# A change to a kernel

A Trainium2 kernel in raw Bass. Each change is traced through the code before it is run; then its result is given, and at the end why.

## The inputs

From the reference program:

~~~python
D_MODEL = 1024
BATCH = 1
SEQ = 256
DEPTH = 4
CHUNK = 64
QBLOCK = 128
ROPE_THETA = 10000.0
EPS = 1e-6
N_MIXERS = 3
N_A = (DEPTH + 2) // 3
N_B = (DEPTH + 1) // 3
N_C = DEPTH // 3
A_WIDTH = D_MODEL
CONV_WIDTH = 3
B_HEADS = 16
B_HEAD_DIM = 64
B_WIDTH = B_HEADS * B_HEAD_DIM
IDX_HEADS = 8
IDX_DIM = 64
IDX_ROPE_DIM = 32
TOPK_MAX = 256
B_IN_COLS = 4 * B_WIDTH + IDX_HEADS * IDX_DIM + IDX_DIM + IDX_HEADS
C_HEADS = 16
C_Q_LORA = 384
C_KV_LORA = 256
C_NOPE = 64
C_ROPE = 32
C_V = 64
C_QK = C_NOPE + C_ROPE
C_WIDTH = C_HEADS * C_V
C_IN_COLS = C_Q_LORA + C_KV_LORA + C_ROPE + C_WIDTH
DEPTH_2 = 2
N_MIXERS_2 = 2
EXPAND = 2
D_INNER = EXPAND * D_MODEL
POOL_WINDOWS = (2, 4, 8, 16)
N_POOL_GROUPS = len(POOL_WINDOWS)
POOL_GROUP_DIM = D_INNER // N_POOL_GROUPS
SB_HEADS = 16
SB_QK_DIM = 64
SB_V_DIM = D_INNER // SB_HEADS
SB_QK_WIDTH = SB_HEADS * SB_QK_DIM
Q_BLOCK = 128
RMS_EPS = 1e-6
N_POOL_LAYERS = (DEPTH_2 + 1) // 2
N_SB_LAYERS = DEPTH_2 // 2
def setup_inputs(seed=0):
    out = dict(first_inputs(seed))
    for name, value in second_inputs(seed + 1).items():
        if name != "x":
            out[name + "_2"] = value
    return out
def setup_inputs(seed=0):
    import zlib
    import numpy as np
    out = dict(_drawn_inputs(seed))
    spreads = {}
    factors = {'b_norm': 2.781,
     'b_q_norm': 8.0,
     'b_k_norm': 8.0,
     'c_norm': 8.0,
     'c_q_lat_norm': 8.0,
     'c_kv_lat_norm': 8.0,
     'c_q_norm': 8.0,
     'c_k_norm': 8.0,
     'norm_g_2': 4.042,
     'pool_scale_2': 7.192,
     'norm_f_2': 2.712}
    for name, (base, spread) in spreads.items():
        noise = np.random.default_rng([zlib.crc32(name.encode()), seed]).standard_normal(out[name].shape)
        drawn = base * np.exp(spread * noise) if base else spread * noise
        out[name] = __import__('jax').numpy.asarray(drawn.astype(out[name].dtype))
    for name, factor in factors.items():
        out[name] = (out[name] * factor).astype(out[name].dtype)
    return out
~~~

## The kernel

This version passes the check below. Parts that the changes do not touch are left out, as marked.

~~~python
from contextlib import ExitStack
import numpy as np
import concourse.bass as bass
from concourse import mybir
F32 = mybir.dt.float32
F32R = mybir.dt.float32r
I32 = mybir.dt.int32
ACT = mybir.ActivationFunctionType
ALU = mybir.AluOpType
ds = bass.ds
P = 128
D = 1024
T = 256
NK = D // P
NT = T // P
SLOT = 4096
# ... lines 17 to 26 left out
A0, B0, C0, A1, P0, S0, END = 0, 10, 22, 32, 42, 58, 74
# ... lines 28 to 46 left out
class Chain:
    def __init__(self, eng, sem):
        self.eng, self.sem, self.n, self.reg, self.per = eng, sem, 0, None, 0
    def value(self):
        return self.n if self.reg is None else self.reg * self.per + self.n
    def link(self, ins):
        self.n += 1
        ins.then_inc(self.sem, 1)
        self.eng.wait_ge(self.sem, self.value())
    def enter(self, reg, first, per):
        self.reg, self.per, self.n, self.start = reg, per, self.n - first * per, self.n
    def leave(self, trips):
        self.reg, self.n = None, self.start + trips * self.per
def build(nc, a, out):
    ctx = ExitStack()
    with ctx:
        base = [16512]
        def at(name, shape, dt, offset):
            return nc.alloc_sbuf_tensor_at(name, shape, dt, offset=offset)
        def put(name, shape, dt=F32):
            n = int(np.prod(shape[1:])) * 4
            offset = base[0]
            base[0] = (offset + n + 31) // 32 * 32
            return at(name, shape, dt, offset)
        raw = [put(f"raw{i}", [P, SLOT]) for i in range(2)]
        whi = [put(f"whi{i}", [P, SLOT], F32R) for i in range(2)]
        wlo = [put(f"wlo{i}", [P, SLOT], F32R) for i in range(2)]
        xT = put("xT", [P, NK, T])
        xh_at = base[0]
# ... lines 76 to 79 stand in the diff
        sqy = at("sqy", [P, 2 * NK, T], F32, yh_at)
        arena_at = base[0]
        arena = put("arena", [P, 48, T])
        tile_bytes = 4 * T
        y2h = at("y2h", [P, NK, T], F32R, arena_at)
        y2l = at("y2l", [P, NK, T], F32R, arena_at + 8 * tile_bytes)
        ySh = at("ySh", [P, NK, T], F32R, arena_at + 32 * tile_bytes)
        ySl = [at(f"ySl{i}", [P, 4, T], F32R, arena_at + 8 * i * tile_bytes) for i in range(2)]
        pad = [at(f"pad{i}", [P, 4, T + 16], F32, arena_at + (16 + 5 * i) * tile_bytes) for i in range(3)]
        ph = at("ph", [P, 4, T], F32R, arena_at + 31 * tile_bytes)
        pl = at("pl", [P, 4, T], F32R, arena_at + 35 * tile_bytes)
        raw_third = at("raw_third", [P, SLOT], F32, arena_at + 32 * tile_bytes)
        upad = at("upad", [P, T + 2], F32, arena_at + 18 * tile_bytes)
        xrow = at("xrow", [P, NT, D], F32, arena_at)
# ... lines 94 to 120 left out
        c_tab = put("c_tab", [P, 2, 2, NT, 32])
        hf = put("hf", [P, 3, 2, NT * HEADS])
        nf = put("nf", [P, NT * HEADS])
        mask = put("mask", [P, W384])
        pick = put("pick", [P, W384])
        r = put("r", [P, T])
        r2 = put("r2", [P, T])
        rT = put("rT", [P, 8])
        wi = put("wi", [P, NT, 8])
        top8 = put("top8", [P, 8])
        stat = put("stat", [P, 4, 4])
        work_at = base[0]
# ... lines 133 to 139 stand in the diff
        ytmp = put("ytmp", [P, T])
        tz = put("tz", [P, 2, T])
        assert base[0] <= 229344, base[0]
        acc = ctx.enter_context(nc.psum_tensor("acc", [P, 4, 512], F32))
        aux = ctx.enter_context(nc.psum_tensor("aux", [P, 4, 512], F32))
        sems = {}
        def sem(name):
            if name not in sems:
                sems[name] = ctx.enter_context(nc.semaphore(name))
            return sems[name]
        landed = [sem("landed0"), sem("landed1")]
        hi_ready, lo_ready = sem("hi_ready"), sem("lo_ready")
        unit_done = sem("unit_done")
        block = ctx.enter_context(nc.Block())
        def acc_tile(s, n):
            return acc[:, 2 * s + n // 2, (n % 2) * T:(n % 2) * T + T]
# ... lines 156 to 166 left out
        def over_heads(ap):
            return ap.rearrange("p (h d) -> p h d", h=1).broadcast_to([P, 8, ap.shape[1]])
# ... lines 169 to 211 left out
        for i, (kind, g) in enumerate(POOL_UNITS):
# ... lines 213 to 222 left out
            k, c = unit_shape(u)
            return (k + 1) // 2 * c, k * c
        def quarters(u, halves):
            return {step: tuple((u, 2 * half + n) for n in range(2)) for half, step in enumerate(halves)}
        SPARSE_SPLITS = {**quarters(B0 + 9, (0, 1)), **quarters(B0 + 10, (2, 3)), **quarters(B0 + 11, (5, 6))}
# ... lines 228 to 233 stand in the diff
        def free_slot(eng, u):
            eng.wait_ge(lo_ready, 2 * u - 2)
        @block.sync
        def _(sp):
            def load(u, pieces):
                if u >= 2:
                    free_slot(sp, u)
                for dst, src in pieces:
                    sp.dma_start(dst, src).then_inc(landed[u % 2], 16)
# ... lines 243 to 254 left out
            def conv_layer(u0, j):
# ... lines 256 to 264 left out
                def step(b, f, guard):
                    dst = slot(b, 8, 512)
                    if guard is not None:
                        sp.wait_ge(lo_ready, guard)
                    for s in range(4):
                        sp.dma_start(dst[:, :, s * P:s * P + P], src[s][:, :, ds(f * P, P)])\
                            .then_inc(landed[b], 16)
# ... lines 272 to 289 left out
            for half in range(2):
                c = slice(512 * half, 512 * half + 512)
                for t in range(NT):
                    sp.dma_start(xrow[:, t, c], a["x"][0, t * P:(t + 1) * P, c]).then_inc(sem(f"x_in{half}"), 16)
# ... lines 294 to 322 left out
            sp.wait_ge(unit_done, S0 + 12)
# ... lines 324 to 330 left out
        def _(act):
            me = Chain(act, sem("act_chain"))
            A = nc.scalar.activation
            def small_inputs(first):
# ... lines 335 to 345 left out
                for dst, src in others:
                    act.dma_start(dst, src).then_inc(sem("grow_in"), 16)
# ... lines 348 to 354 left out
            def first_quarter(u, q):
                c = slice(1024 * q, 1024 * q + 1024)
                act.wait_ge(sem(f"first_in{q}" if u == 0 else f"second_in{q}"), 32)
                A(whi[u][:, c], raw[u][:, c], ACT.Copy).then_inc(sem("first_hi") if q % 2 == 0 else hi_ready, 1)
            def split_half(b, lo, hi, third=False):
                A(whi[b][:, lo:hi], (raw_third if third else raw[b])[:, lo:hi], ACT.Copy).then_inc(hi_ready, 1)
            def split_quarter(u, q):
                if q == 0:
                    act.wait_ge(landed[u % 2], 64 * (u // 2))
                    act.wait_ge(unit_done, u - 1)
                c = half_cut(u)[1] // 4
# ... lines 366 to 371 stand in the diff
                    act.wait_ge(landed[u % 2], 64 * (u // 2))
                    if u >= 2:
                        act.wait_ge(unit_done, u - 1)
                    split_half(u % 2, 0, cut)
                if 1 in part:
                    split_half(u % 2, cut, end)
            def renorm(m, gain):
                if gain is not None:
                    for n in range(NK):
                        act.wait_ge(sem("x_ready"), 4 * m + n // 2 + 1)
                        A(xh[:, n, :], xT[:, n, :], ACT.Copy, scale=G[:, gain + n:gain + n + 1])\
# ... lines 383 to 385 left out
                for n in range(2):
                    act.wait_ge(sem("x_ready"), 4 * m + 2 * n + 2)
                    A(arena[:, 4 * n:4 * n + 4, :], xT[:, 4 * n:4 * n + 4, :], ACT.Square)\
# ... lines 389 to 393 left out
                    A(rT[:, 4:6], rT[:, 2:4], ACT.Exp, scale=-0.5).then_inc(sem("sd_ready"), 1)
                    return
                A(rT[:, 2:4], rT[:, 0:2], ACT.Sqrt).then_inc(sem("sd_ready"), 1)
            def y_high(count, dst, src):
                act.wait_ge(sem("y_ready"), count)
# ... lines 399 to 423 stand in the diff
            for q in range(4):
                first_quarter(1, q)
            act.wait_ge(sem("angle_ready"), 2)
            for s in range(2):
                A(trig[:, s, :, :], work[:, 2 + s, 0:96].rearrange("p (t c) -> p t c", t=NT), ACT.Sin)\
                    .then_inc(sem("trig_ready"), 1)
            root(0)
            conv_layer(A0, 0)
# ... lines 432 to 434 left out
            def first_half(u):
                act.wait_ge(landed[u % 2], 64 * (u // 2))
                act.wait_ge(unit_done, u - 1)
                for q in range(2):
                    c = slice(1024 * q, 1024 * q + 1024)
                    A(whi[u % 2][:, c], raw[u % 2][:, c], ACT.Copy).then_inc(hi_ready if q else sem("quarter_hi"), 1)
            act.wait_ge(unit_done, B0 + 1)
            for t in range(NT):
                A(raw_slot(t), acc[:, t, :], ACT.Copy).then_inc(sem("tok_raw"), 1)
            first_half(B0 + 2)
            root(1, log=True)
            def token_raw(e):
                act.wait_ge(unit_done, TOKEN_UNITS[e] + 1)
# ... lines 448 to 470 left out
            act.wait_ge(unit_done, B0 + 2)
            A(kif[:, :], acc[0:72, 2, 0:T], ACT.Copy).then_inc(sem("ki_flat"), 1)
# ... lines 473 to 480 left out
            A(arena[:, 36, :], aux[:, 0, 0:T], ACT.Copy).then_inc(sem("ki_out"), 1)
# ... lines 482 to 512 left out
            def values(v, u, n, s):
                act.wait_ge(unit_done, u + 1)
# ... lines 515 to 520 left out
            def silu(t, n, count):
                act.wait_ge(sem("z_raw"), count)
                A(arena[:, t:t + n, :], arena[:, t:t + n, :], ACT.Silu).then_inc(sem("z_ready"), 1)
            tanhs = [0]
            def half_tanh(t, count):
# ... lines 526 to 529 left out
                A(tz[:, :, :], arena[:, t:t + 2, :], ACT.Tanh).then_inc(sem("tanh_ready"), 1)
# ... lines 531 to 567 left out
            def turn_copy(i):
                act.wait_ge(sem("head_turned"), i + 1)
                dst, gain = turn_out(i)
                A(dst, heads96(turn_bank(i)), ACT.Copy, scale=G[0:96, gain:gain + 1]).then_inc(sem("turn_out_a"), 1)
            def log_root(src, dst, wait, count, signal):
                act.wait_ge(sem(wait), count)
                me.link(A(dst, src, ACT.Ln))
                A(dst, dst, ACT.Exp, scale=-0.5).then_inc(sem(signal), 1)
# ... lines 576 to 584 left out
            act.wait_ge(unit_done, C0 + 2)
# ... lines 586 to 593 left out
            A(lat[:, 0, 0:336], acc[:, 2, 0:336], ACT.Copy, scale=lfac[:, 2:3]).then_inc(sem("lat_a"), 1)
# ... lines 595 to 601 left out
            for c in range(4):
# ... lines 603 to 606 left out
                A(kfull[2 * (c // 2)][:, h:h + 4, 0:64], src[:, :, 0:64], ACT.Copy).then_inc(sem("k_raw_a"), 1)
                A(vC[:, 0, 256 * c:256 * c + 256].rearrange("p (h d) -> p h d", d=64), src[:, :, 64:128], ACT.Copy)\
                    .then_inc(sem("kv_out_a"), 1)
                for t in range(NT):
                    e = 2 * c + t
                    act.wait_ge(sem("k_raw_v" if t else "k_raw_a"), c + 1)
                    if e >= 4:
                        act.wait_ge(sem("k_summed"), e - 3)
# ... lines 615 to 619 left out
            for c in range(4):
# ... lines 621 to 624 left out
                A(qraw[2 * g][:, h:h + 4, :], src, ACT.Copy).then_inc(sem("q_out_a"), 1)
                for t in range(NT):
# ... lines 627 to 629 left out
                    A(work[:, 4 + t, :].rearrange("p (h d) -> p h d", d=96), qraw[2 * g + t][:, h:h + 4, :], ACT.Square)\
                        .then_inc(sem("q_squared"), 1)
# ... lines 632 to 644 left out
            split_quarter(C0 + 7, 0)
            turn_copy(10)
            split_quarter(C0 + 7, 1)
# ... lines 648 to 651 left out
            split(A1 + 1)
            root(3)
            conv_layer(A1, 3)
            nc.scalar.preload_act_table_set("natural_log_exp_and_others")
            renorm(4, G_N2)
# ... lines 657 to 678 stand in the diff
            renorm(5, G_N2 + 8)
            split(S0 + 1)
            root(5)
            split(S0 + 2)
            split(S0 + 3)
# ... lines 684 to 689 left out
            for i in range(HEADS + 1):
                if i in FILLED:
                    kind, n = FILLERS[FILLED.index(i)]
# ... lines 693 to 731 left out
        def _(dve):
# ... lines 733 to 735 left out
            def split_half(b, lo, hi, third=False):
                TT(wlo[b][:, lo:hi], (raw_third if third else raw[b])[:, lo:hi], whi[b][:, lo:hi].bitcast(F32),
                   ALU.subtract).then_inc(lo_ready, 1)
            def first_quarter(u, q):
                c = slice(1024 * q, 1024 * q + 1024)
                if q % 2 == 0:
                    dve.wait_ge(sem("first_hi"), 2 * u + q // 2 + 1)
                else:
                    dve.wait_ge(hi_ready, 2 * u + q // 2 + 1)
# ... lines 745 to 757 stand in the diff
                    dve.wait_ge(hi_ready, 2 * u + 1)
                    split_half(u % 2, 0, cut)
                if 1 in part:
                    dve.wait_ge(hi_ready, 2 * u + 2)
                    split_half(u % 2, cut, end)
            def renorm(m, gain):
                for c in range(5):
                    if c < 4:
# ... lines 766 to 769 left out
                        elif m:
                            dve.wait_ge(unit_done, (A0, B0, C0, A1, P0, S0, END)[m])
                        dst = xT[:, 2 * c:2 * c + 2, :]
                        src = (acc[:, 2 + c, :] if c < 2 else aux[:, c - 2, :]) if m in (2, 3, 6) else aux[:, c, :]
                        src = src.rearrange("p (n t) -> p n t", n=2)
                        if m == 0:
                            V.tensor_copy(dst, src).then_inc(sem("x_ready"), 1)
                        else:
                            TT(dst, src, dst, ALU.add).then_inc(sem("x_ready"), 1)
# ... lines 779 to 786 left out
            def token_squares(m):
# ... lines 788 to 790 left out
                TT(arena[:, 0, :], arena[:, 0, :], arena[:, 1, :], ALU.add).then_inc(sem("sq_sum"), 1)
# ... lines 792 to 795 left out
            def factor(m, square=False, spread=True, log=False):
                dve.wait_ge(sem("ssq_done"), m + 1)
                TS(rT[:, 0:2], aux[:, 0, 0:2], 1.0 / D, EPS, ALU.mult, ALU.add).then_inc(sem("ms_ready"), 1)
# ... lines 799 to 813 left out
            def take(u, t, name, scale=None, s=None, space=acc):
                dve.wait_ge(unit_done, u + 1)
                for c in range(2):
                    src, dst = two(space[:, 2 * (u % 2 if s is None else s) + c, :]), arena[:, t + 2 * c:t + 2 * c + 2, :]
# ... lines 818 to 823 left out
            me.link(V.tensor_copy(G[:, 0:16], acc[:, 3, 0:16]))
# ... lines 825 to 829 left out
            V.tensor_copy(G[:, 16:G_COLS], aux[:, 2, 16:G_COLS]).then_inc(sem("g_ready"), 1)
            dve.wait_ge(sem("g_ready"), 1)
            factor(0, square=True)
            def conv_layer(u0, j2, k):
                cgS, u0t, zr, bgr, sz, c1, g, yA = (arena[:, n, :] for n in (10, 11, 12, 13, 14, 15, 16, 17))
# ... lines 835 to 864 stand in the diff
            split(B0 + 1)
            def mean_square(m):
                dve.wait_ge(sem("ssq_done"), m + 1)
                TS(rT[:, 0:2], aux[:, 0, 0:2], 1.0 / D, EPS, ALU.mult, ALU.add).then_inc(sem("ms_ready"), 1)
            def first_half(u):
                for q in range(2):
                    c = slice(1024 * q, 1024 * q + 1024)
                    if q == 0:
                        dve.wait_ge(sem("quarter_hi"), 1)
                    else:
                        dve.wait_ge(hi_ready, 2 * u + 1)
                    TT(wlo[u % 2][:, c], raw[u % 2][:, c], whi[u % 2][:, c].bitcast(F32), ALU.subtract)\
                        .then_inc(lo_ready if q else sem("quarter_lo"), 1)
# ... lines 878 to 883 left out
            def token_turn(e):
                for j in (2 * e, 2 * e + 1):
# ... lines 886 to 891 left out
                    sin = idx_tab[:, 1, t, :] if e == 0 else qk_tab[:, 1 - e % 2, 1, t, :]
# ... lines 893 to 905 left out
            def half_mean(g):
                dve.wait_ge(sem("square_used"), 4 * g + 4)
                TS(half_heads(0, g), half_heads(0, g), 1 / 64, EPS, ALU.mult, ALU.add).then_inc(sem("hmB_ready"), 1)
# ... lines 909 to 1049 left out
            def turn_copy(i):
                dve.wait_ge(sem("head_turned"), i + 1)
                dst, gain = turn_out(i)
                TS(dst, heads96(turn_bank(i)), G[0:96, gain:gain + 1], None, ALU.mult).then_inc(sem("turn_out_v"), 1)
            def latent_low(n):
                gain = G_KVL + n - 3 if n >= 3 else G_QL + n
                STT(yl[:, n, :], aux_tile(n - 3) if n >= 3 else acc_tile(1, n), G[:, gain:gain + 1],
                    yh[:, n, :].bitcast(F32), ALU.mult, ALU.subtract).then_inc(sem("latl_ready"), 1)
# ... lines 1058 to 1068 left out
            TS(lms[:, :], lms[:, :], EPS, None, ALU.add).then_inc(sem("lat_ms"), 1)
# ... lines 1070 to 1079 left out
            TS(lat[:, 1, 0:336], acc[:, 3, 0:336], lfac[:, 3:4], None, ALU.mult).then_inc(sem("lat_v"), 1)
# ... lines 1081 to 1101 left out
            for c in range(4):
# ... lines 1103 to 1111 left out
                for t in range(NT):
                    e = 2 * c + t
                    dve.wait_ge(sem("k_squared"), e + 1)
                    V.tensor_reduce(hf[:, 0, 1, HEADS * t + 4 * c:HEADS * t + 4 * c + 4],
                                    k_square(e).rearrange("p (h d) -> p h d", d=64), mybir.AxisListType.X, ALU.add)\
                        .then_inc(sem("k_summed"), 1)
                if c % 2:
                    g = c // 2
                    dve.wait_ge(sem("k_summed"), 4 * g + 4)
# ... lines 1121 to 1125 left out
            for c in range(4):
# ... lines 1127 to 1134 left out
                for t in range(NT):
                    dve.wait_ge(sem("q_squared"), 2 * c + t + 1)
                    V.tensor_reduce(hf[:, 0, 0, HEADS * t + 4 * c:HEADS * t + 4 * c + 4],
                                    work[:, 4 + t, :].rearrange("p (h d) -> p h d", d=96), mybir.AxisListType.X, ALU.add)\
                        .then_inc(sem("q_summed"), 1)
                if c % 2:
                    dve.wait_ge(sem("q_summed"), 4 * g + 4)
                    TS(c_heads(0, 0, g), c_heads(0, 0, g), 1 / 96, EPS, ALU.mult, ALU.add).then_inc(sem("q_ms"), 1)
                if c == 1:
                    split(C0 + 6)
                if c == 2:
                    turn_copy(1)
# ... lines 1147 to 1154 stand in the diff
            renorm(3, G_A + 8)
            split(A1 + 1)
            factor(3, square=True)
            conv_layer(A1, 1, 1)
            gate_n[0] = 32
# ... lines 1160 to 1167 left out
            def pool_y_low(g):
                dve.wait_ge(sem("yh_ready"), 32 + g + 1)
# ... lines 1170 to 1173 left out
            for i, (kind, g) in enumerate(POOL_UNITS):
                dve.wait_ge(unit_done, P0 + i + 1)
                psum = [two(acc[:, 2 * (i % 2) + c, :]) for c in range(2)]
                if kind == "x":
                    if g:
                        dve.wait_ge(sem("pooled"), g)
# ... lines 1180 to 1218 left out
            for i in range(HEADS + 3):
                if 1 <= i <= HEADS:
# ... lines 1221 to 1223 left out
                    STT(l, work[:, h % 2, :], 0.0, l, ALU.max, ALU.add).then_inc(sem("sp_ready"), 1)
                if i in FILLED:
                    kind, n = FILLERS[FILLED.index(i)]
                    if kind == "z":
                        take(S0 + 6 + FILLED.index(i), 32 + 4 * n, "z_raw", s=1)
                if i < HEADS:
# ... lines 1230 to 1232 left out
                    TT(work[:, i % 2, :], aux[:, i % 2, 0:W384], mask[:, :], ALU.add).then_inc(sem("zs_ready"), 1)
# ... lines 1234 to 1242 left out
                if i >= 3:
# ... lines 1244 to 1247 left out
                    TT(ytmp[:, :], acc[:, h % 2, 0:T], arena[:, 32 + h, :], ALU.mult).then_inc(sem("y_ready"), 1)
# ... lines 1249 to 1264 left out
            STT(rT[:, 0:2], lss[:, 4:6], 1.0 / D, lss[:, 6:8], ALU.mult, ALU.add).then_inc(sem("ms_ready"), 1)
# ... lines 1266 to 1275 left out
        def _(pool):
# ... lines 1277 to 1288 left out
            def y_low(dst, src, high):
                yl_n[0] += 1
                pool.wait_ge(sem("yh_ready"), yl_n[0])
                TT(dst, src, high.bitcast(F32), ALU.subtract).then_inc(sem("yl_ready"), 1)
            def conv_layer(k):
                cgS, u0t, zr, bgr, sz, c1, g, yA = (arena[:, n, :] for n in (10, 11, 12, 13, 14, 15, 16, 17))
# ... lines 1295 to 1300 left out
                with pool.Fori(0, 8) as j:
                    pool.wait_ge(sem("u0_ready"), j + (8 * k + 1))
                    TT(upad[:, 2:T + 2], u0t, r2[:, :], ALU.mult).then_inc(sem("u_ready"), 1)
                    pool.wait_ge(sem("acc_free"), j + (8 * k + 1))
                    pool.wait_ge(sem("sz_ready"), j + (8 * k + 1))
                    TT(g, bgr, sz, ALU.mult).then_inc(sem("gate_ready"), 1)
                    pool.wait_ge(sem("yh_ready"), j + (y0 + 1))
# ... lines 1308 to 1327 left out
            def token_squares(m):
# ... lines 1329 to 1331 left out
                TT(arena[:, 0, :], arena[:, 0, :], arena[:, 1, :], ALU.add).then_inc(sem("sq_sum"), 1)
# ... lines 1333 to 1349 left out
            for half in range(2):
                c = slice(16 * half, 16 * half + 16)
                nc.gpsimd.tensor_copy(idx_tab[:, 0, :, c], cosI).then_inc(sem("tab_ready"), 1)
                TS(idx_tab[:, 1, :, c], sinI, 1.0 if half else -1.0, None, ALU.mult).then_inc(sem("tab_ready"), 1)
# ... lines 1354 to 1363 left out
            def token_rope(j):
# ... lines 1365 to 1367 left out
                if e == 0:
                    raw, turn = raw[:, :, 0:32], turn[:, :, 0:32]
                    cos = idx_tab[:, 0, t, :]
                else:
                    cos = qk_tab[:, 1 - e % 2, 0, t, :]
# ... lines 1373 to 1384 left out
            def y_parts(hi, lo):
                pool.wait_ge(sem("y_ready"), yl_n[0] + 1)
                nc.gpsimd.tensor_copy(hi, ytmp[:, :]).then_inc(sem("yh_ready"), 1)
# ... lines 1388 to 1396 left out
            sin = c_tab[:, 1, 1, :, :]
            TT(krt[:, :, 0:16], krs[:, :, 16:32], sin[:, :, 0:16], ALU.mult)
            me.link(TT(krt[:, :, 16:32], krs[:, :, 0:16], sin[:, :, 16:32], ALU.mult))
            me.link(TT(krs[:, :, :], krs[:, :, :], c_tab[:, 1, 0, :, :], ALU.mult))
            me.link(TT(krs[:, :, :], krs[:, :, :], krt[:, :, :], ALU.add))
            for g in range(2):
                pool.wait_ge(sem("k_factor"), g + 1)
                for t in range(NT):
                    k, f = kfull[2 * g + t], c_heads(1, 1, g)[:, t, :].rearrange("p (h d) -> p h d", d=1)
                    TT(k[:, :, 0:64], k[:, :, 0:64], f.broadcast_to([P, 8, 64]), ALU.mult)
# ... lines 1407 to 1413 stand in the diff
                    TT(qturn[:, :, 0:16], q[:, :, 16:32], over_heads(sin[:, 0:16]), ALU.mult)
                    me.link(TT(qturn[:, :, 16:32], q[:, :, 0:16], over_heads(sin[:, 16:32]), ALU.mult))
                    me.link(TT(q, q, over_heads(cos), ALU.mult))
                    TT(q, q, qturn[:, :, :], ALU.add).then_inc(sem("q_done"), 1)
                    pool.wait_ge(sem("q_done"), 2 * g + t + 1)
# ... lines 1419 to 1423 left out
            for i in range(3):
                ins = nc.gpsimd.memset(pad[i][:, :, 0:16], 0.0)
# ... lines 1426 to 1428 left out
            for g in range(4):
                pool.wait_ge(sem("xb_taken"), 2 * g + 2)
                src = 0
                for n in range(ORDER[g] + 1):
                    w, lo = 2 ** n, 2 ** (n + 1) - 1
                    dst = 1 + n % 2
# ... lines 1435 to 1440 left out
                TT(pad[2][:, :, mid], pad[src][:, :, mid], pad[0][:, :, mid], ALU.subtract).then_inc(sem("pooled"), 1)
                pool.wait_ge(sem("ph_ready"), g + 1)
                TT(pl[:, :, :], pad[2][:, :, mid], ph[:, :, :].bitcast(F32), ALU.subtract).then_inc(sem("pl_ready"), 1)
# ... lines 1444 to 1452 left out
        def _(pe):
            def mm(out_, lhsT, rhs, start, stop=False):
                return nc.tensor.matmul(out_, lhsT, rhs, start=start, stop=stop, skip_group_check=True)
            def three(out_, wh, wl, h, l, start):
                mm(out_, wh, h, start)
                mm(out_, wh, l, False)
                return mm(out_, wl, h, False)
            def w_view(u, k, c):
                return (whi[u % 2][:, 0:k * c].rearrange("p (k c) -> p k c", k=k),
                        wlo[u % 2][:, 0:k * c].rearrange("p (k c) -> p k c", k=k))
            def unit(u, tiles, h, l, before=None, k0=0, first=True, part=None):
                K, C = unit_shape(u)
                wh, wl = w_view(u, K, C)
                ka, kn = part or (0, K)
                for k in range(ka, ka + kn):
                    if u < 2 and k % 4 == 0:
# ... lines 1469 to 1475 stand in the diff
                    if before:
                        before(k)
                    for n, (o, c, m) in enumerate(tiles):
                        ins = three(o, wh[:, k, c:c + m], wl[:, k, c:c + m], h[:, k0 + k, :], l[:, k0 + k, :],
                                    first and k == 0 and n % 2 == 0)
                if ka + kn == K:
                    ins.then_inc(unit_done, 1)
            def in_tiles(s):
                return [(acc_tile(s, n), P * n, P) for n in range(4)]
# ... lines 1485 to 1515 left out
            def out_unit(u, k0, h, l, wait, first):
                unit(u, [(aux_tile(n), P * n, P) for n in range(NK)], h, l, wait, k0=k0, first=first)
            def last_out_unit(u, k0, h, l, before):
                wh, wl = w_view(u, 4, 1024)
                pe.wait_ge(lo_ready, 2 * u + 2)
# ... lines 1521 to 1527 left out
                ins.then_inc(unit_done, 1)
            pe.wait_ge(sem("ident_in"), 16)
            for n in range(NK):
# ... lines 1531 to 1536 left out
                if n == 1:
                    pe.wait_ge(sem("a_norm_in"), 16)
                    nc.tensor.transpose(acc[:, 3, 0:16], grow[0:16, 0, :], ident[0:16, 0:16])\
# ... lines 1540 to 1543 left out
                nc.tensor.transpose(aux[:, 2, 0:P], grow[:, 0, :], ident)
                nc.tensor.transpose(aux[:, 2, P:P + 18], grow[0:18, 1, :], ident[0:18, 0:18]).then_inc(sem("g_psum"), 1)
            def out_pair(u, y0):
                out_unit(u, 0, yh, yl, lambda kt: pe.wait_ge(sem("yl_ready"), y0 + kt + 1), True)
                last_out_unit(u + 1, 4, yh, yl, lambda: pe.wait_ge(sem("yl_ready"), y0 + 8))
# ... lines 1549 to 1566 stand in the diff
                k_, c_ = unit_shape(u)
                wh, wl = w_view(u, k_, c_)
                for k in range(part[0], part[0] + part[1]):
                    if u == B0 + 2 and k in (0, 2):
                        pe.wait_ge(lo_ready if k else sem("quarter_lo"), 2 * u + 1 if k else 1)
                    elif k in (0, 4):
                        pe.wait_ge(lo_ready, 2 * u + 1 + k // 4)
                    if before:
                        before(k)
                    for t in range(NT):
                        tok = slice(t * P, t * P + P)
                        ins = three(acc[:, 2 * (u % 2) + t, 0:c_], xh[:, k, tok], xl[:, k, tok], wh[:, k, :],
                                    wl[:, k, :], k == 0)
                if sum(part) == 8:
                    ins.then_inc(unit_done, 1)
# ... lines 1582 to 1598 left out
            def taken(name, count):
                pe.wait_ge(sem(name), count)
# ... lines 1601 to 1615 left out
            def index_scores(h):
# ... lines 1617 to 1624 left out
                mm(o[:, P:W384], arena[rows, t, P:T], arena[rows, 36, :], True).then_inc(sem("idx_s"), 1)
# ... lines 1626 to 1654 left out
            def v_unit(u, s, k0=0, kn=8):
                wh, wl = w_view(u, 8, 512)
                for k in range(k0, k0 + kn):
                    if k in (0, 4):
                        pe.wait_ge(lo_ready, 2 * u + 1 + k // 4)
# ... lines 1660 to 1663 left out
                if k0 + kn == 8:
                    ins.then_inc(unit_done, 1)
# ... lines 1666 to 1685 left out
            def attention_out(u, y0, k, half):
                wh, wl = w_view(u, 4, 1024)
                if k % 2 == 0:
                    pe.wait_ge(lo_ready, 2 * u + 1 + k // 2)
# ... lines 1690 to 1694 left out
                if k == 3 and half == 1:
                    ins.then_inc(unit_done, 1)
# ... lines 1697 to 1718 left out
            def paired_heads(layer, q, k, v, filler):
                h0 = HEADS * layer
                for j in range(HEADS // 2 + 2):
                    if j < HEADS // 2:
# ... lines 1723 to 1728 left out
                        for i in (2 * j, 2 * j + 1):
                            mm(aux[:, i % 2, P:W384], q(i)[:, P:T], k(i), True).then_inc(sem("s_psum"), 1)
# ... lines 1731 to 1758 left out
            def attention_last_out(u, y0):
                for k in range(2, 4):
                    attention_out(u, y0, k, 1)
                wh, wl = w_view(u + 1, 4, 1024)
                pe.wait_ge(lo_ready, 2 * u + 4)
# ... lines 1764 to 1770 left out
                ins.then_inc(unit_done, 1)
# ... lines 1772 to 1794 left out
            def latent_event(e, u, n0, kn, c, width):
                wh, wl = w_view(u, *unit_shape(u))
                tok = slice(e % 2 * P, e % 2 * P + P)
                for k in range(kn):
                    if c == 0 and e % 2 == 0 and k in (0, (kn + 1) // 2):
                        pe.wait_ge(lo_ready, 2 * u + 1 + (k > 0))
# ... lines 1801 to 1824 left out
            taken("k_done", 4)
            for i in range(4, 8):
                turn_heads(i)
            taken("q_done", 2)
            for i in range(8, 12):
# ... lines 1830 to 1836 stand in the diff
            conv_layer(A1, 3, 1, 24)
            def pool_first(k):
                x_wait(4)(k)
                if k == 5:
                    square_sums(4)
                if k == 7:
                    spread(4)
            for i, (kind, g) in enumerate(POOL_UNITS):
                if i >= 2:
                    kind2, g2 = POOL_UNITS[i - 2]
                    taken(*{"x": ("xb_taken", 2 * g2 + 2), "z": ("z_raw", 4 + g2 + 1),
                            "mix": ("y_ready", 32 + g2 + 1)}[kind2])
                if kind == "mix":
                    taken("pl_ready", g + 1)
                unit(P0 + i, in_tiles(i % 2), *((ph, pl) if kind == "mix" else (xh, xl)),
                     pool_first if i == 0 else None)
            for h in range(3):
                src = (yh, yl) if h < 2 else (y2h, y2l)
                out_unit(P0 + 12 + h, 4 * (h % 2), *src,
                         lambda kt, h=h: pe.wait_ge(sem("yl_ready"), 32 + h + 1), h == 0)
            last_out_unit(P0 + 15, 4, y2h, y2l, lambda: pe.wait_ge(sem("yl_ready"), 36))
            unit(S0, in_tiles(0), xh, xl, x_wait(5))
# ... lines 1859 to 1868 left out
            def stick_out(u, kt, half):
                wh, wl = w_view(u, 4, 1024)
                if half == 0 and kt % 2 == 0:
                    pe.wait_ge(lo_ready, 2 * u + 1 + kt // 2)
# ... lines 1873 to 1879 left out
                if kt == 3 and half == 1:
                    ins.then_inc(unit_done, 1)
            for i in range(HEADS + 2):
                if i < HEADS and i % 2 == 0:
# ... lines 1884 to 1887 left out
                    for h in (i, i + 1):
                        mm(aux[:, h % 2, T:W384], k(h)[:, P:T], q(h)[:, P:T], True).then_inc(sem("z_psum"), 1)
                if 1 <= i <= HEADS:
# ... lines 1891 to 1897 left out
                    mm(o[:, T:W384], tri, sp[:, T:W384], False).then_inc(sem("c_psum"), 1)
                if i < len(FILL):
                    f, k0, kn = FILL[i]
                    if k0 == 0:
                        kind, n = FILLERS[f - 1] if f else ("v", 0)
# ... lines 1903 to 1918 left out
                if i >= 2:
# ... lines 1920 to 1928 left out
                    mm(o[:, P:T], vS[:, 1, P * h:P * h + P], w[:, T:W384], False).then_inc(sem("sb_pv"), 1)
# ... lines 1930 to 1941 left out
            wh, wl = w_view(u, 4, 1024)
            pe.wait_ge(lo_ready, 2 * u + 2)
            pe.wait_ge(sem("yl_ready"), 52)
            for n in range(NK):
# ... lines 1946 to 1950 left out
                if n == NK - 1:
                    ins.then_inc(unit_done, 1)
# ... lines 1953 to 1978 left out
~~~

## The check

Each version is built for the chip and then run in the instruction-level simulator with its race detector on. The run must end, and the outputs must be finite and agree with the reference within bounds. A version can fail by a data race, a semaphore race, a deadlock, NaN or inf, wrong values, a read of memory that it has not written, or a refusal by the build. The simulator fills memory that was never written with NaN and refuses most reads of bytes that still belong to an earlier tile.

## Change 1, to the kernel above

~~~diff
--- before.py
+++ after.py
@@ -76,6 +76,7 @@
         xh, xl = put("xh", [P, NK, T], F32R), put("xl", [P, NK, T], F32R)
         yh_at = base[0]
         yh, yl = put("yh", [P, NK, T], F32R), put("yl", [P, NK, T], F32R)
+        xhl = at("xhl", [P, 2 * NK, T], F32R, xh_at)
         sqx = at("sqx", [P, 2 * NK, T], F32, xh_at)
         sqy = at("sqy", [P, 2 * NK, T], F32, yh_at)
         arena_at = base[0]
@@ -133,7 +134,7 @@
         work = put("work", [P, 6, W384])
         qraw = [at("qraw0", [P, 8, 96], F32, work_at), at("qraw1", [P, 8, 96], F32, work_at + 8 * W384),
                 at("qraw2", [P, 8, 96], F32, yh_at + 5 * tile_bytes), at("qraw3", [P, 8, 96], F32, yh_at + 13 * tile_bytes)]
-        qturn = put("qturn", [P, 8, 32])
+        qturn, qturn_v = put("qturn", [P, 8, 32]), at("qturn_v", [P, 8, 32], F32, arena_at + 44 * tile_bytes)
         krs, krt = put("krs", [P, NT, 32]), put("krt", [P, NT, 32])
         lss, lms, lfac, lscr = put("lss", [P, 8]), put("lms", [P, 4]), put("lfac", [P, 4]), put("lscr", [P, 4])
         rr, krc = put("rr", [P, NT]), put("krc", [P, NT])
@@ -228,6 +229,7 @@
         MLA_SPLITS = {0: ((C0 + 7, 2), (C0 + 7, 3)), **quarters(C0 + 8, (2, 3)), **quarters(C0 + 9, (5, 6))}
         SPARSE_TANH = {0: (24,), 1: (26,), 4: (28,), 5: (30,)}
         MLA_TANH = {1: (40,), 2: (42,), 4: (44,), 5: (46,)}
+        PARTS = (0, 1, 3, 2)
         FILLERS = (("v", 1), ("z", 1), ("z", 2), ("v", 2), ("z", 3), ("v", 3))
         FILL = [(f, 4 * half, 4) for f in range(6) for half in range(2)]
         FILLED = (2, 4, 6, 8, 10, 12)
@@ -366,6 +368,8 @@
                 ins = A(whi[u % 2][:, c * q:c * q + c], raw[u % 2][:, c * q:c * q + c], ACT.Copy)
                 if q % 2:
                     ins.then_inc(hi_ready, 1)
+                elif u == C0 + 7 and q == 0:
+                    ins.then_inc(sem("quarter_hi"), 1)
             def split(u, part=(0, 1)):
                 cut, end = half_cut(u)
                 if 0 in part:
@@ -399,25 +403,51 @@
                 A(dst, src, ACT.Copy).then_inc(sem("yh_ready"), 1)
             y_count = [0]
             def conv_layer(u0, m):
-                cgS, zr, sz, yA = (arena[:, n, :] for n in (10, 12, 14, 17))
-                def step(b, i, j, u):
-                    act.wait_ge(unit_done, u + 1)
-                    A(cgS, acc_tile(b, 1), ACT.Copy).then_inc(sem("cg_ready"), 1)
-                    act.wait_ge(landed[b], i * 64 + 64 * (u0 // 2 + 1))
-                    third = isinstance(u, int) and u == A0
-                    split_half(b, 0, SLOT // 2, third)
+                cgS, u0t, zr, bgr, sz, yA = (arena[:, n, :] for n in (10, 11, 12, 13, 14, 17))
+                def copy_c(j):
+                    act.wait_ge(unit_done, u0 + j + 1)
+                    A(cgS, acc_tile(j, 1), ACT.Copy).then_inc(sem("cg_ready"), 1)
+                def silu_z(j):
                     act.wait_ge(sem("zr_ready"), ky + j + 1)
                     A(sz, zr, ACT.Silu).then_inc(sem("sz_ready"), 1)
-                    split_half(b, SLOT // 2, SLOT, third)
+                def high(j):
                     act.wait_ge(sem("y_ready"), y0 + j + 1)
-                    A(yh[:, ds(j, 1), :], yA, ACT.Copy).then_inc(sem("yh_ready"), 1)
+                    A(yh[:, j, :], yA, ACT.Copy).then_inc(sem("yh_ready"), 1)
+                def low(j, i, dst, used):
+                    if i < 3:
+                        act.wait_ge(sem("part_psum"), 18 * (ky // 8) + 3 * (j - 2) + i + 1)
+                    else:
+                        act.wait_ge(unit_done, u0 + j + 1)
+                    act.wait_ge(sem(used), ky + j)
+                    A(dst, acc[:, PARTS[i], T:2 * T], ACT.Copy).then_inc(sem("part_low"), 1)
                 y0 = y_count[0]
                 ky = 0 if m == 0 else 8
-                for b in range(2):
-                    step(b, 0, b, u0 + b)
-                with act.Fori(1, 4) as i:
-                    for b in range(2):
-                        step(b, i, i * 2 + b, i * 2 + (u0 + b))
+                copy_c(0)
+                act.wait_ge(landed[0], 64 * (u0 // 2 + 1))
+                split_half(0, 0, SLOT // 2, m == 0)
+                silu_z(0)
+                split_half(0, SLOT // 2, SLOT, m == 0)
+                high(0)
+                copy_c(1)
+                split(u0 + 3, (0,))
+                silu_z(1)
+                split(u0 + 3, (1,))
+                high(1)
+                low(2, 0, bgr, "gate_ready")
+                low(2, 1, cgS, "u0_ready")
+                low(2, 2, zr, "sz_ready")
+                silu_z(2)
+                low(2, 3, u0t, "u_ready")
+                for j in range(3, 8):
+                    split(u0 + j + 1)
+                    low(j, 0, bgr, "gate_ready")
+                    low(j, 1, cgS, "u0_ready")
+                    high(j - 1)
+                    low(j, 2, zr, "sz_ready")
+                    silu_z(j)
+                    low(j, 3, u0t, "u_ready")
+                split(u0 + 9)
+                high(7)
                 y_count[0] += 8
                 split(u0 + 10)
             renorm(0, G_A)
@@ -657,22 +687,27 @@
             split(P0 + 1, (0,))
             root(4, log=True)
             split(P0 + 1, (1,))
+            def pooled_high(g):
+                act.wait_ge(sem("pooled"), g + 1)
+                A(ph[:, :, :], pad[2][:, :, 16:16 + T], ACT.Copy).then_inc(sem("ph_ready"), 1)
             for i, (kind, g) in enumerate(POOL_UNITS):
                 if kind == "x":
                     split(P0 + i + 2)
                 elif kind == "z":
                     split(P0 + i + 2)
+                    if g == 0:
+                        pooled_high(0)
                     act.wait_ge(sem("z_raw"), 4 + g + 1)
                     A(arena[:, 39:43, :], arena[:, 39:43, :], ACT.Silu).then_inc(sem("z_ready"), 1)
                 else:
                     y_count[0] += 1
                     dst = (yh if g < 2 else y2h)[:, 4 * (g % 2):4 * (g % 2) + 4, :]
                     y_high(y_count[0], dst, arena[:, 39:43, :])
+                    if g == 2:
+                        pooled_high(3)
                     split(P0 + i + 2)
-                if (kind, g) in (("z", 0), ("mix", 0), ("mix", 1), ("mix", 2)):
-                    n = g + (kind == "mix")
-                    act.wait_ge(sem("pooled"), n + 1)
-                    A(ph[:, :, :], pad[2][:, :, 16:16 + T], ACT.Copy).then_inc(sem("ph_ready"), 1)
+                    if g < 2:
+                        pooled_high(g + 1)
             split(P0 + 14)
             split(P0 + 15)
             split(S0)
@@ -745,13 +780,17 @@
                 TT(wlo[u][:, c], raw[u][:, c], whi[u][:, c].bitcast(F32), ALU.subtract)\
                     .then_inc(sem("first_lo") if q % 2 == 0 else lo_ready, 1)
             def split_quarter(u, q):
-                if q % 2 == 0:
+                if u == C0 + 7 and q == 0:
+                    dve.wait_ge(sem("quarter_hi"), 2)
+                elif q % 2 == 0 or (u == C0 + 7 and q == 1):
                     dve.wait_ge(hi_ready, 2 * u + 1 + q // 2)
                 c = half_cut(u)[1] // 4
                 c = slice(c * q, c * q + c)
                 ins = TT(wlo[u % 2][:, c], raw[u % 2][:, c], whi[u % 2][:, c].bitcast(F32), ALU.subtract)
                 if q % 2:
                     ins.then_inc(lo_ready, 1)
+                elif u == C0 + 7 and q == 0:
+                    ins.then_inc(sem("quarter_lo"), 1)
             def split(u, part=(0, 1)):
                 cut, end = half_cut(u)
                 if 0 in part:
@@ -835,30 +874,53 @@
                 w0 = G_CW + 24 * j2
                 def col(n, j):
                     return G[:, ds(j + n, 1)]
-                def step(b, j, u):
-                    dve.wait_ge(unit_done, u + 1)
-                    TT(zr, acc_tile(b, 3), r[:, :], ALU.mult).then_inc(sem("zr_ready"), 1)
-                    dve.wait_ge(sem("cg_ready"), j + (8 * k + 1))
-                    TT(u0t, cgS, acc_tile(b, 2), ALU.mult).then_inc(sem("u0_ready"), 1)
-                    TT(bgr, acc_tile(b, 0), r[:, :], ALU.mult).then_inc(sem("acc_free"), 1)
-                    dve.wait_ge(hi_ready, u * 2 + 5)
-                    third = isinstance(u, int) and u == A0
-                    split_half(b, 0, SLOT // 2, third)
-                    dve.wait_ge(sem("u_ready"), j + (8 * k + 1))
+                def evict(j):
+                    dve.wait_ge(unit_done, u0 + j + 1)
+                    TT(zr, acc_tile(j, 3), r[:, :], ALU.mult).then_inc(sem("zr_ready"), 1)
+                    dve.wait_ge(sem("cg_ready"), 2 * k + j + 1)
+                    TT(u0t, cgS, acc_tile(j, 2), ALU.mult).then_inc(sem("u0_ready"), 1)
+                    TT(bgr, acc_tile(j, 0), r[:, :], ALU.mult).then_inc(sem("acc_free"), 1)
+                def add_high(j, i, dst):
+                    n = 24 * k + 4 * (j - 2) + i + 1
+                    dve.wait_ge(sem("part_low"), n)
+                    TT(dst, acc[:, PARTS[i], 0:T], dst, ALU.add).then_inc(sem("part_free"), 1)
+                    dve.wait_ge(sem("part_free"), n)
+                def taps(j):
+                    dve.wait_ge(sem("u_ready"), 8 * k + j + 1)
                     me.link(TS(c1, upad[:, 2:T + 2], col(w0 + 16, j), col(G_CB + 8 * j2, j), ALU.mult, ALU.add))
                     me.link(STT(c1, upad[:, 1:T + 1], col(w0 + 8, j), c1, ALU.mult, ALU.add))
                     me.link(STT(c1, upad[:, 0:T], col(w0, j), c1, ALU.mult, ALU.add))
-                    dve.wait_ge(hi_ready, u * 2 + 6)
-                    split_half(b, SLOT // 2, SLOT, third)
-                    dve.wait_ge(sem("gate_ready"), j + (8 * k + 1))
+                def gated(j):
+                    dve.wait_ge(sem("gate_ready"), 8 * k + j + 1)
                     TT(yA, c1, g, ALU.mult).then_inc(sem("y_ready"), 1)
-                for b in range(2):
-                    step(b, b, u0 + b)
-                with dve.Fori(1, 4) as i:
-                    me.enter(i, 1, 6)
-                    for b in range(2):
-                        step(b, i * 2 + b, i * 2 + (u0 + b))
-                me.leave(3)
+                def low(u, half, third=False):
+                    dve.wait_ge(hi_ready, 2 * u + 1 + half)
+                    split_half(u % 2, SLOT // 2 * half, SLOT // 2 * half + SLOT // 2, third)
+                evict(0)
+                low(u0 + 2, 0, k == 0)
+                taps(0)
+                low(u0 + 2, 1, k == 0)
+                gated(0)
+                evict(1)
+                low(u0 + 3, 0)
+                taps(1)
+                for j in range(2, 8):
+                    if j > 2:
+                        taps(j - 1)
+                        low(u0 + j + 1, 0)
+                    gated(j - 1)
+                    add_high(j, 0, bgr)
+                    TT(bgr, bgr, r[:, :], ALU.mult).then_inc(sem("acc_free"), 1)
+                    add_high(j, 1, cgS)
+                    low(u0 + j + 1, 1)
+                    add_high(j, 2, zr)
+                    TT(zr, zr, r[:, :], ALU.mult).then_inc(sem("zr_ready"), 1)
+                    add_high(j, 3, u0t)
+                    TT(u0t, cgS, u0t, ALU.mult).then_inc(sem("u0_ready"), 1)
+                taps(7)
+                low(u0 + 9, 0)
+                gated(7)
+                low(u0 + 9, 1)
             conv_layer(A0, 0, 0)
             split(A0 + 10)
             renorm(1, G_B)
@@ -1147,8 +1209,16 @@
                     turn_copy(3)
             turn_copy(5)
             turn_copy(7)
+            dve.wait_ge(sem("q_squared"), 8)
+            q = qraw[3][:, :, 64:96]
+            cos, sin = c_tab[:, 0, 0, 1, :], c_tab[:, 0, 1, 1, :]
+            dve.wait_ge(sem("k_summed"), 8)
+            me.link(TT(qturn_v[:, :, 0:16], q[:, :, 16:32], over_heads(sin[:, 0:16]), ALU.mult))
+            me.link(TT(qturn_v[:, :, 16:32], q[:, :, 0:16], over_heads(sin[:, 16:32]), ALU.mult))
+            me.link(TT(q, q, over_heads(cos), ALU.mult))
+            TT(q, q, qturn_v[:, :, :], ALU.add).then_inc(sem("q_done_v"), 1)
+            split_quarter(C0 + 7, 0)
             q_factor(0)
-            split_quarter(C0 + 7, 0)
             split_quarter(C0 + 7, 1)
             softmax_heads(1, mask, 40)
             split(A1)
@@ -1407,7 +1477,7 @@
                     TT(k[:, :, 64:96], over_heads(krs[:, t, :]), f.broadcast_to([P, 8, 32]), ALU.mult)\
                         .then_inc(sem("k_done"), 1)
             for g in range(2):
-                for t in range(NT):
+                for t in range(NT - g):
                     pool.wait_ge(sem("q_squared"), 4 * g + 3 + t)
                     q = qraw[2 * g + t][:, :, 64:96]
                     cos, sin = c_tab[:, 0, 0, t, :], c_tab[:, 0, 1, t, :]
@@ -1469,7 +1539,9 @@
                         pe.wait_ge(sem("first_lo"), 2 * u + k // 4 + 1)
                     if u < 2 and k % 4 == 2:
                         pe.wait_ge(lo_ready, 2 * u + k // 4 + 1)
-                    if u >= 2 and k == 0:
+                    if u == C0 + 7 and k in (0, 2):
+                        pe.wait_ge(lo_ready if k else sem("quarter_lo"), 2 * u + 1 if k else 2)
+                    elif u >= 2 and k == 0:
                         pe.wait_ge(lo_ready, 2 * u + 1)
                     if u >= 2 and k == (K + 1) // 2:
                         pe.wait_ge(lo_ready, 2 * u + 2)
@@ -1549,18 +1621,21 @@
             def conv_layer(u0, m, k, y0):
                 unit(u0, in_tiles(0), xh, xl, x_wait(m))
                 unit(u0 + 1, in_tiles(1), xh, xl, spread_late(m))
-                whv, wlv = zip(*(w_view(b, 8, 512) for b in range(2)))
-                with pe.Fori(1, 4) as i:
-                    for b in range(2):
-                        pe.wait_ge(sem("acc_free"), i * 2 + (8 * k + b - 1))
+                for j in range(2, 8):
+                    u = u0 + j
+                    wh, wl = w_view(u, 8, 512)
+                    for i, n in enumerate(PARTS):
+                        if j == 2:
+                            pe.wait_ge(sem("acc_free"), 8 * k + (1 if i < 2 else 2))
+                        else:
+                            pe.wait_ge(sem("part_free"), 24 * k + 4 * (j - 3) + i + 1)
+                        c = slice(P * n, P * n + P)
                         for kt in range(8):
-                            if kt in (0, 4):
-                                pe.wait_ge(lo_ready, i * 4 + (2 * (u0 + b) + 1 + kt // 4))
-                            for n in range(4):
-                                ins = three(acc_tile(b, n), whv[b][:, kt, P * n:P * n + P],
-                                            wlv[b][:, kt, P * n:P * n + P], xh[:, kt, :], xl[:, kt, :],
-                                            kt == 0 and n % 2 == 0)
-                        ins.then_inc(unit_done, 1)
+                            if n == 0 and kt in (0, 4):
+                                pe.wait_ge(lo_ready, 2 * u + 1 + kt // 4)
+                            mm(acc[:, n, :].rearrange("p (a t) -> p a t", a=2), wh[:, kt, c], xhl[:, kt::8, :], kt == 0)
+                            ins = mm(acc[:, n, T:2 * T], wl[:, kt, c], xh[:, kt, :], False)
+                        ins.then_inc(sem("part_psum") if i < 3 else unit_done, 1)
                 out_pair(u0 + 8, y0)
             conv_layer(A0, 0, 0, 0)
             def token_unit(u, before=None, part=(0, 8)):
@@ -1830,7 +1905,8 @@
                 turn_heads(i)
             def mla_heads_filler(f):
                 if f == 0:
-                    taken("q_done", 4)
+                    taken("q_done", 3)
+                    taken("q_done_v", 1)
                 mla_filler(f)
             paired_heads(1, lambda h: arena[0:96, h, :], lambda h: arena[0:96, 16 + h, :], vC, mla_heads_filler)
             attention_last_out(C0 + 8, 16)
~~~

### Trace

1. The hunks in order.
 - `xhl` is an alias at `xh_at` with shape [P, 16, T], covering xh then xl.
 - `qturn_v` is an alias at arena tile 44, 256 floats (one tile).
 - `PARTS = (0, 1, 3, 2)`.
 - ACT: `split_quarter` adds a `quarter_hi` increment for C0+7. `conv_layer` is unrolled with `low` copies from `acc[:, PARTS[i], T:2T]`. The `pooled_high` order moves.
 - DVE: `split_quarter` waits change, `conv_layer` is unrolled with `add_high`, and a rope block for `qraw[3]` is added.
 - Pool: the q rope loop shrinks to `range(NT - g)`.
 - PE: `unit` waits change, the conv loop uses 512-wide matmuls over acc banks 0..3, and `taken("q_done", 3)` plus `q_done_v` appear.

2. Matmul operands. `xhl[:, kt::8, :]` picks tiles kt and kt+8, which are xh[kt] and xl[kt], provided xl starts at xh_at + 8 tiles. xh holds 8*256*4 = 8192 bytes, a multiple of 32, so xl follows directly. The moving size is 2*256 = 512 and the output `acc[:, n, :]` is one 2 KiB bank, which the Trainium skill's PSUM page allows. Columns 0:T get wh·xh, and columns T:2T get wh·xl plus wl·xh. The sum matches `three`. `start` with kt == 0 clears the whole bank and writes all 512 columns, and the `wl` matmul then accumulates. This closes.

3. Bank mapping. In the old tiles, acc_tile(s, n) is bank 2s + n//2, half n%2. For j = 0, PE uses banks 0 and 1; for j = 1, banks 2 and 3. In the new scheme bank n holds part n, with 0 = b gate, 1 = cg, 2 = value and 3 = z. The PARTS order is 0, 1, 3, 2, and ACT's `low` targets bgr, cgS, zr, u0t match. DVE `add_high` uses the same order.

4. Is bank 0 free at j = 2? PE waits `acc_free >= 8k+1` for i < 2, which needs evict(0) finished: zr from bank 1, cgS copied, u0t from bank 1, and bgr from bank 0 last. `acc_free` rises at the last read on DVE. ACT's copy of acc_tile(0,1) precedes it through `cg_ready`. Banks 0 and 1 are free. For i = 2, 3 the count is 8k+2, after evict(1). Banks 2 and 3 are free.

5. For j >= 3, PE waits `part_free >= 24k + 4(j-3) + i + 1`. DVE increments it per `add_high(j-1, i)` at n = 24k + 4(j-3) + i + 1. Equal. Each `add_high` waits `part_low >= n`, so ACT's read of the low half is over before DVE reads the bank, and PE's write is over before ACT reads. The total per layer is 24, so k = 1 starts at 24.

6. `part_psum`: three per unit and six units give 18. ACT waits 18*(ky//8) + 3(j-2) + i + 1, and ky is 0 or 8. Part i = 3 waits `unit_done >= u0+j+1`. PE completes in order, so the last matmul suffices.

7. Low destinations. bgr at j waits `gate_ready >= ky+j`, and Pool's j-1 product is number 8k + j. cgS waits `u0_ready >= ky+j`, the count after unit j-1. zr waits `sz_ready` (ACT's own silu, which read zr), at ky + j. u0t waits `u_ready >= ky+j`; Pool reads u0t once per trip. Each names the last reader of the earlier unit. cgS's reader is DVE's u0t product, which gives `u0_ready`. In-place `TT(bgr, bgr, r)` follows `dve.wait_ge(part_free, n)`, closing the same-engine read after write. u0t's product reads cgS, finished by part_free n-2, and u0t by n.

8. `cg_ready`. It now increments only twice per layer, from `copy_c(0)` and `copy_c(1)`, and DVE's wait `2*k + j + 1` fits. copy_c(1) overwrites cgS, which DVE reads in evict(0). ACT reaches it after `high(0)`, whose wait `y_ready >= y0+1` follows gated(0), itself after the `u0_ready` product through Pool's `u_ready`. Ordered.

9. zr at evict(1) on DVE: silu_z(0) must have read zr. DVE's gated(0) waits `gate_ready`, and Pool's gate waits `sz_ready`. Ordered. bgr and u0t at evict(1) follow gate 1 and `u_ready` 1 likewise. For sz: ACT's silu_z(j) overwrites sz after Pool's gate j-1 read it; low(j,0) waits `gate_ready >= ky+j`, and for j = 1 high(0) covers it.
 - For g: Pool's gate j overwrites g while DVE's gated(j-1) reads it. Pool waits `yh_ready >= j+y0+1` at the end of each trip, and ACT's high(j) follows `y_ready`. Closed.

10. Does the order deadlock? Trip j = 3.
 - ACT: split(u0+4), low(3,0), low(3,1), high(2), low(3,2).
 - DVE: taps(2), low(u0+4,0), gated(2), add_high(3,0), add_high(3,1), low(u0+4,1), add_high(3,2).
 - taps(2) needs `u_ready` 3, which needs Pool past trip 1 (yh_ready y0+2, high(1), done) and u0_ready 3 from DVE's j = 2.
 - ACT split(u0+4) waits for landing and `unit_done >= u0+3`. That is the finish of unit 2, available.
 - low(3,0) waits `gate_ready >= 3`: Pool trip 2 needs `acc_free` 3 and `sz_ready` 3 from silu_z(2). Done.
 - low(3,1) waits `u0_ready` 3. high(2) waits gated(2), which needs hi_ready 2(u0+4)+1, given by split. low(3,2) uses bank 3, whose PE pass waits `part_free` 3 of unit 2. Fine.
 - PE at unit 3 needs lo_ready for slot u0+3, both halves, given in low(u0+3,1) inside DVE's j = 2 trip after add_high(2,1). add_high(2,1) needs unit 2 only. Fine.

11. hi and lo counts.
 - The first conv layer: ACT split_half of u0+2 uses b = 0, split(u0+3..u0+9), then split(u0+10) at the end. Old code covered u0+2..u0+9, then u0+10. Equal.
 - `split` waits `landed >= 64*(u//2)`; slot loads of u0+2 used 64*(u0//2+1), equal to u//2 for u0+2. For A0, unit 2 uses raw_third, and old waits for b = 1 trip 0 gave 64*(u0//2+1) = 64*((u0+3)//2). Equal.
 - split(u) waits `unit_done >= u-1`, so unit u-2 is finished before whi is overwritten. For u0+9 that is u0+8, after unit 7. split(u0+10) waits u0+9, unchanged.
 - On DVE, overwriting wlo follows hi_ready, which follows that wait.
 - raw_third lies in arena tiles 32..47, apart from tiles 10..17.

12. Loader side. sp's conv steps wait guards on `lo_ready`. For u0+j the lo order is unchanged in count, so guards hold, though those lines are left out.

13. Conv end. out_unit(u0+8) writes aux, and attention or token units later write acc banks 0..3. token_unit B0 comes after the renorm wait chain, since its xh needs x_ready, which follows `out_bank` or unit_done of the out units; add_high reads precede y. Ordered. In A1, acc on entry is covered by the unchanged unit calls. yA at 17 is overwritten by gated(j) after high(j-1)? gated(j) waits gate_ready j+1, and Pool trip j follows `yh_ready` of j-1. Closed.

14. c1 and upad: taps(j) writes c1 after gated(j-1) on DVE, read then write, with a covering wait of DVE in between: `part_free` from a later add_high, or `cg_ready` for taps(1). gated(j-1) reads c1 linked. For j = 2, taps(1), gated(1), and then taps(2) at j = 3. Pool's upad write at trip j follows yh_ready j-1, after taps. In the old Fori, `me.per` accounting is gone and chain links are simply counted. `col` uses `ds(j+n,1)` with integers, legal.

15. Pool mixing. Units run in POOL_UNITS order, partly left out. Old ph writes came after split, z_ready or mix. New pooled_high(g+1) in mix g < 2 keeps its place; (0) moves before z 0's silu; (3) moves before split at mix 2. ph overwriting needs mix g finished and Pool's pl read finished: y_high for mix g follows `y_ready`, after unit_done of mix g. mix g needed pl_ready. For pooled_high(0) before silu: it waits `pooled >= 1`, from Pool after both `xb_taken`. Does xb_taken or DVE's x evict need z_ready from z 0? Pool's pooled 0 needs no unit but x 0, and its pad work. ph tiles 31..34 against pooling tiles 39..42 do not overlap. pooled_high(3) before split(P0+i+2): pooled 4 needs xb_taken 8, hence x 3 done; if x 3 came after mix 2 in POOL_UNITS, its weight split might be behind. A unit after mix 2 at index i+1 was already split at i-1, and the order list is left out; an x 3 anywhere after mix 2 would hang, and the old code also waited for pooled 4 in the same iteration just after split i+2.

16. The C0+7 quarters. `quarter_hi` had 1 increment from first_half(B0+2); now 2. DVE's old wait 1 and new wait 2 fit, and `quarter_lo` likewise. DVE q = 1 waits hi_ready 2u+1, which ACT's q = 1 gives. PE waits quarter_lo 2 at k = 0, lo_ready 2u+1 at k = 2, and 2u+2 at (K+1)//2. C0+7's K is left out; with K = 8, a quarter is 2 k tiles, and lo_ready 2u+1 covers quarters 0 and 1, consistent. If only K = 4, k = 2 waits 2u+1 and then 2u+2 as well, still safe.

17. The rope for qraw[3]. Pool's old g = 1, t = 1 is now DVE. q_squared 8 means ACT has squared it (wait 4*1+3+1 = 8 in Pool). `qturn_v` at tile 44 needs earlier readers ended: `k_summed >= 8` covers k_square, the old tenant presumably, and DVE's own. The chain links order the adds: the first two TTs linked, then the cos product, then the sum, with q_done_v. q_factor(0) then follows and turn_heads for i >= 12 wait q_done_v through `taken`. qraw[3] columns 64:96, written by DVE's q_out_v copies, are covered by q_squared only if the q raw half t = 1 was written before the squares, which must read them. Are tables c_tab ready on DVE? They were scaled before by Pool, and c_tab is written far earlier; its lines are left out.

18. Does DVE reach this point without waiting on Pool's later work? Pool's rope loop gives the `q_done` increments, now 3, which PE waits for. Arena tile 44 for MLA heads: q heads at tiles 0..15, k heads at 16..31, tanh z at 40..47 via MLA_TANH. z tile 44 is written by a filler take after `mla_heads_filler`, later on DVE itself, behind the chain links of q_factor(0), whose waits cover the sum.

19. The riskiest accesses are `low` into bgr, cgS, zr and u0t, closed by `act.wait_ge(sem(used), ky + j)`, and the bank reuse, closed by `part_free`. Accumulation group checks are off by `skip_group_check=True`. DVE and ACT never share a bank at once: add_high waits part_low, and j = 2's bank 1 copy follows acc_free. The forecast is a pass, with the left-out table and arena lines as the remaining doubt.

Verdict before the run: it passes the check (chance of passing: 77 in 100).

### Result

The version read memory that it had not written, or went out of bounds.

~~~text
RuntimeError: Attempt to read data for sbuf tensor xhl_60 (id: 17) accessed memory that's potentially conflicting with
  - xh_56 (line 65, 
~~~

## Trying a fix

The message, cut after "line 65,", says that a read through `xhl_60` (id 17) touches bytes held by another tensor, `xh_56`. Counted from the printed listing, line 65 is the `return nc.alloc_sbuf_tensor_at(...)` in `at`, which makes both. ACT's `renorm` writes `xh[:, n, :]`; nothing printed writes `xhl`. From conv unit 2 on, PE reads `xhl[:, kt::8, :]`, tiles kt and kt+8, whose addresses are right but whose bytes were written under the names `xh` and `xl`. The added line `xhl = at(...)` set this off. Step 2 checked the addresses alone. A repair needs one tensor for writer and reader: allocating `xhl` and slicing `xh` and `xl` from it mends every use at once. `qturn_v`, the other new alias, is written through its own name before its reads.

~~~diff
--- before.py
+++ after.py
@@ -74,8 +74,8 @@
         xT = put("xT", [P, NK, T])
         xh_at = base[0]
-        xh, xl = put("xh", [P, NK, T], F32R), put("xl", [P, NK, T], F32R)
+        xhl = put("xhl", [P, 2 * NK, T], F32R)
+        xh, xl = xhl[:, 0:NK, :], xhl[:, NK:2 * NK, :]
         yh_at = base[0]
         yh, yl = put("yh", [P, NK, T], F32R), put("yl", [P, NK, T], F32R)
-        xhl = at("xhl", [P, 2 * NK, T], F32R, xh_at)
         sqx = at("sqx", [P, 2 * NK, T], F32, xh_at)
         sqy = at("sqy", [P, 2 * NK, T], F32, yh_at)
~~~

Writes of `xh` and `xl` and the 512-wide reads now name one tensor. It takes 16 tiles from `xh_at`, as the two did, so `yh_at`, `sqx` and the space total stay put. `xh` and `xl` become slices that are sliced again, as `wh` and `q` already are. A left-out line that needs a tensor handle would break. The larger doubt is a fault beyond the first wide matmul, in the rope block or the pooling order, which this stop hid. Chance of passing: 79 in 100.

The patched version passed the check.

The run confirms that reads and writes under one tensor satisfy the check; the patched version was not run on a chip. It places the same values at the same addresses with the same waits, so it quiets the check, and no overlap or part of the change is given up. The try states as fact that values are written under `xl`; that writer rests on left-out lines.

## Why change 1 failed

The deciding rule is in the statement of the check: the simulator refuses most reads of bytes that still belong to an earlier tile. To that check, an overlay may reuse space, but it does not inherit the contents.

Before the change, PE took the two halves under their own names: `three` was called with `xh[:, kt, :]` and `xl[:, kt, :]`.

On a chip the alias would read the intended values: `unit(u0, in_tiles(0), xh, xl, x_wait(m))` already consumes the same data on PE before this loop. Only the checker objects (not run on a chip).

The trace in hindsight. Step 2 failed. It tested the view by address alone, "provided xl starts at xh_at + 8 tiles", and ended "This closes". It assumed that equal addresses make a read through a new name legal, and never asked who writes those bytes under `xhl`.

In the printed lines the passing kernel's alias `raw_third` is no precedent for sharing contents: `split_half` selects it by name on ACT and on DVE, and the load that fills it is left out.

Step 19 repeated the omission by naming the `low` destinations as the riskiest accesses, although the new PE operand was read under a name that no printed line writes. The counts in steps 4 to 6 for `acc_free`, `part_free` and `part_psum` stand on recount. The aside in step 16 that K = 4 would be "still safe" is false, though this failure does not turn on it: a quarter would then be one k tile, and PE would read quarter 1 at k = 1, while it waits for that quarter's `lo_ready` count, 2u+1, only at k = 2.

To carry over. When a change adds a second allocation over live bytes in order to read them, here two buffers as one operand, check that those bytes are written under that same tensor. Matching addresses do not satisfy the simulator's ownership check, whereas slices of one allocation do.
